# A change to a kernel

A Trainium2 kernel in raw Bass. Each change is traced through the code before it is run; then its result is given, and at the end why.

## The inputs

From the reference program:

~~~python
D_MODEL = 1024
BATCH = 1
SEQ = 1024
DEPTH = 2
DEC_BATCH = 8
DEC_SEQ = 4
PAST_LEN = 512
PAGE_SIZE = 128
N_MIXERS = 2
N_A_LAYERS = (DEPTH + 1) // 2
N_B_LAYERS = DEPTH // 2
N_HEADS = 8
HEAD_DIM = D_MODEL // N_HEADS
N_KV_HEADS = 2
GROUP = N_HEADS // N_KV_HEADS
IDX_HEADS = 8
IDX_DIM = 64
TOPK_MAX = 256
Q_BLOCK = 128
POOL_WINDOWS = (2, 4, 8, 16)
N_POOL_GROUPS = len(POOL_WINDOWS)
POOL_GROUP_DIM = D_MODEL // N_POOL_GROUPS
POOL_STATE = max(POOL_WINDOWS) - 1
D_FF = 4 * D_MODEL
RMS_EPS = 1e-6
Q_W = N_HEADS * HEAD_DIM
KV_W = N_KV_HEADS * HEAD_DIM
QI_W = IDX_HEADS * IDX_DIM
PROJ_SPLITS = (Q_W, Q_W + KV_W, Q_W + 2 * KV_W, Q_W + 2 * KV_W + QI_W, Q_W + 2 * KV_W + QI_W + IDX_DIM)
D_PROJ = Q_W + 2 * KV_W + QI_W + IDX_DIM + IDX_HEADS
kernel_name = 'dsa_pool_hybrid_step'
_drawn_inputs = setup_inputs
def setup_inputs(seed: int = 0) -> dict:
    key = jax.random.key(seed)
    ks = jax.random.split(key, 24)
    f32 = jnp.float32
    n_pages = PAST_LEN // PAGE_SIZE
    n_used = DEC_BATCH * n_pages
    n_pool = n_used + n_used // 4
    def nrm(k, shape, s):
        return jax.random.normal(k, shape, f32) * s
    page_table = jax.random.permutation(ks[6], n_pool)[:n_used].reshape(DEC_BATCH, n_pages).astype(jnp.int32)
    return {
        'x_prompt': nrm(ks[0], (BATCH, SEQ, D_MODEL), 1.0),
        'x_sample': nrm(ks[1], (DEC_BATCH, DEC_SEQ, D_MODEL), 1.0),
        'cache_k': nrm(ks[2], (N_A_LAYERS, n_pool, PAGE_SIZE, N_KV_HEADS, HEAD_DIM), 1.0),
        'cache_v': nrm(ks[3], (N_A_LAYERS, n_pool, PAGE_SIZE, N_KV_HEADS, HEAD_DIM), 1.0),
        'cache_kidx': nrm(ks[4], (N_A_LAYERS, n_pool, PAGE_SIZE, IDX_DIM), 1.0),
        'state_pool': nrm(ks[5], (N_B_LAYERS, DEC_BATCH, POOL_STATE, D_MODEL), 1.0),
        'page_table': page_table,
        'c_prompt': nrm(ks[7], (BATCH, D_MODEL), 1.0),
        'c_sample': nrm(ks[8], (DEC_BATCH, D_MODEL), 1.0),
        'norm_mix_g': 1.0 + nrm(ks[9], (DEPTH, D_MODEL), 0.05),
        'norm_ffn_g': 1.0 + nrm(ks[10], (DEPTH, D_MODEL), 0.05),
        'w_mod': nrm(ks[11], (DEPTH, D_MODEL, 6 * D_MODEL), 0.5 * D_MODEL ** -0.5),
        'b_mod': nrm(ks[12], (DEPTH, 6 * D_MODEL), 0.02),
        'dsa_w_in': nrm(ks[13], (N_A_LAYERS, D_MODEL, D_PROJ), D_MODEL ** -0.5),
        'dsa_w_o': nrm(ks[14], (N_A_LAYERS, N_HEADS * HEAD_DIM, D_MODEL), (N_HEADS * HEAD_DIM) ** -0.5),
        'pool_w': nrm(ks[15], (N_B_LAYERS, N_POOL_GROUPS, POOL_GROUP_DIM, POOL_GROUP_DIM), POOL_GROUP_DIM ** -0.5),
        'pool_scale': 1.0 + nrm(ks[16], (N_B_LAYERS, D_MODEL), 0.1),
        'w_up': nrm(ks[17], (DEPTH, D_MODEL, D_FF), D_MODEL ** -0.5),
        'w_down': nrm(ks[18], (DEPTH, D_FF, D_MODEL), D_FF ** -0.5),
        'final_norm_g': 1.0 + nrm(ks[19], (D_MODEL,), 0.05),
    }
def setup_inputs(seed=0):
    import zlib
    import numpy as np
    out = dict(_drawn_inputs(seed))
    spreads = {}
    factors = {}
    for name, (base, spread) in spreads.items():
        noise = np.random.default_rng([zlib.crc32(name.encode()), seed]).standard_normal(out[name].shape)
        drawn = base * np.exp(spread * noise) if base else spread * noise
        out[name] = __import__('jax').numpy.asarray(drawn.astype(out[name].dtype))
    for name, factor in factors.items():
        out[name] = (out[name] * factor).astype(out[name].dtype)
    return out
~~~

## The kernel

This version passes the check below. Parts that the changes do not touch are left out, as marked.

~~~python
from contextlib import ExitStack
import numpy as np
import concourse.bass as bass
from concourse import mybir
ALU = mybir.AluOpType
ACT = mybir.ActivationFunctionType
F32 = mybir.dt.float32
F32R = mybir.dt.float32r
I32 = mybir.dt.int32
D = 1024
SEQ = 1024
NB = 8
# ... lines 13 to 26 left out
P = 128
KT8 = D // P
NS = NB * DT
ROWS = SEQ + NS
NC = 3
CW = ROWS // NC
# ... lines 33 to 38 left out
SC_ATT = HD ** -0.5
SC_IDX = ID ** -0.5
# ... lines 41 to 51 left out
SR = 4
AHEAD = 3
FB = 8
# ... lines 55 to 58 left out
U_POOL = U_MLP0 + 8 * FB
# ... lines 60 to 63 left out
G_POOL = G_MLP0 + 24 * FB
G_MLP1 = G_POOL + 24
# ... lines 66 to 75 stand in the diff
    c[:, C_ID:C_ID + P] = np.eye(P)
# ... lines 77 to 82 stand in the diff
    for g in range(2):
        same = (b[None, :] == (j + 4 * g)[:, None]) & (u[None, :] == t[:, None])
        c[:, C_SEL + 32 * g:C_SEL + 32 * g + 32] = same
        c[0:NS, C_RB + 128 * g:C_RB + 128 * g + 128] = same.T
    c[0:NS, C_CMS:C_CMS + DT] = np.where(np.arange(DT)[None, :] <= u[:, None], 0.0, NEG)
# ... lines 88 to 107 left out
def hybrid_step(nc, x_prompt, x_sample, cache_k, cache_v, cache_kidx, state_pool, page_table, c_prompt, c_sample,
# ... lines 109 to 111 left out
    with ctx:
        top = [(nc.sbuf_base + 63) // 64 * 64]
        def at(name, shape, dt, offset):
            assert offset + 4 * int(np.prod(shape[1:])) <= nc.sbuf_usable_end, name
            return nc.alloc_sbuf_tensor_at(name, shape, dt, offset=offset)
        def sb(name, shape, dt=F32):
            offset = top[0]
            top[0] = (offset + 4 * int(np.prod(shape[1:])) + 31) // 32 * 32
            return at(name, shape, dt, offset)
        def region(start):
            here = [start]
            def put(name, shape, dt=F32):
                offset = here[0]
                here[0] = (offset + 4 * int(np.prod(shape[1:])) + 31) // 32 * 32
                return at(name, shape, dt, offset)
            return put
        cst = sb("cst", [P, C_ALL])
# ... lines 129 to 135 stand in the diff
        cand_f = cand[:, :].bitcast(F32)
        wiq = sb("wiq", [P, TILES, IH])
        x = sb("x", [P, KT8, ROWS])
        wraw = sb("wraw", [P, 2, UNIT])
        whi = sb("whi", [P, 2, UNIT], F32R)
        wlo = sb("wlo", [P, 2, UNIT], F32R)
        r1 = top[0]
        hhi = sb("hhi", [P, KT8, ROWS], F32R)
        hlo = sb("hlo", [P, KT8, ROWS], F32R)
# ... lines 145 to 153 left out
        put = region(r1)
        mraw = put("mraw", [P, 4, KT8, 256])
        xrow = put("xrow", [P, 4, D])
        sqx = put("sqx", [P, 2, KT8, P])
        vrow = put("vrow", [P, 2, P])
        crow = put("crow", [9, D])
# ... lines 160 to 166 stand in the diff
        n1 = hf.manual_sbuf_range[1]
        sq = put("sq", [P, 4, CW])
        acc = put("acc", [P, NC, CW])
# ... lines 170 to 175 left out
        put = region(s1)
        hidh = put("hidh", [P, 4, ROWS], F32R)
        hidl = put("hidl", [P, 4, ROWS], F32R)
        assert hidl.manual_sbuf_range[1] <= n1
        put = region(relu.manual_sbuf_range[0])
        hrow = put("hrow", [P, 2, SEQ])
# ... lines 182 to 190 stand in the diff
        put = region(r1)
        yrow = put("yrow", [P, 2, D])
        put = region(r1)
# ... lines 194 to 203 left out
        krow = put("krow", [P, 4, 328])
# ... lines 205 to 215 left out
        put = region(kpg.manual_sbuf_range[1])
        kts = put("kts", [P, 2, KV, PAST])
        junk_a = at("junk_a", [P, SEQ], F32, tie.manual_sbuf_range[0])
        junk_v = at("junk_v", [P, SEQ], F32, tie_run.manual_sbuf_range[0])
        mraw1 = [at(f"mraw1_{i}", [P, KT8, 256], F32, t.manual_sbuf_range[0]) for i, t in enumerate((wraw, whi, wlo))]
        put = region(kpg.manual_sbuf_range[0])
        vn = put("vn", [DT, NB, KW])
        mks = put("mks", [P, 2, SL])
# ... lines 224 to 230 stand in the diff
        assert vpg6.manual_sbuf_range[1] <= wi.manual_sbuf_range[1]
        vpg = [vpg2[:, b] for b in range(2)] + [vpg6[:, b] for b in range(NB - 2)]
        put = region(ssm.manual_sbuf_range[0])
# ... lines 234 to 238 left out
        def bank(i):
            return pair[i // 2][:, i % 2, :]
        def wide(i):
            return pair[i][:, :, :].rearrange("p a b -> p (a b)")
# ... lines 243 to 248 left out
        def ident_of(n):
            return cst[0:n, C_ID:C_ID + n]
        def sem(name):
            return ctx.enter_context(nc.semaphore(name))
# ... lines 253 to 256 left out
        gains_t, gains_done, crow_t, cexp_done, csil_done = (sem(n) for n in (
            "gains_t", "gains_done", "crow_t", "cexp_done", "csil_done"))
        xt_ready, xt_done = sem("xt_ready"), sem("xt_done")
        mod_mm, mod_row, mod_t, mod_done = sem("mod_mm"), sem("mod_row"), sem("mod_t"), sem("mod_done")
        hi_ready, lo_ready = sem("hi_ready"), sem("lo_ready")
        up_ready, up_empty = sem("up_ready"), sem("up_empty")
        down_ready, down_empty = sem("down_ready"), sem("down_empty")
# ... lines 264 to 268 left out
        t_ready, hh_ready, hs_done, hf_ready = sem("t_ready"), sem("hh_ready"), sem("hs_done"), sem("hf_ready")
        vchain, pchain = sem("vchain"), sem("pchain")
        vt_t, vr_done, kiwi_moved = sem("vt_t"), sem("vr_done"), sem("kiwi_moved")
        out_st = sem("out_st")
# ... lines 273 to 282 left out
        vpg_in = [sem(f"vpg_in{i}") for i in range(NB)]
# ... lines 284 to 292 left out
            "qk_ready", "neg_done", "exp_done", "rec_done", "prob_done"))
# ... lines 294 to 299 stand in the diff
        pool_st = sem("pool_st")
# ... lines 301 to 307 left out
        def chain(eng, ins, key, signal):
            eng.wait_ge(signal, signalled(ins, key, signal))
# ... lines 310 to 330 left out
        def mod1_landed(pe, n):
            pe.wait_ge(mraw1_in[MOD_SLOT[n]], 16 * MOD_SLOT[:n + 1].count(MOD_SLOT[n]))
# ... lines 333 to 344 stand in the diff
            dve.wait_ge(mod_t, n + 1)
            dve.tensor_tensor(mod[:, layer, 2 * m:2 * m + 2, :], src[:, 0:18].rearrange("p (a b) -> p a b", a=2),
# ... lines 347 to 361 left out
        def load_unit(sp, u, dst, src, first=False):
# ... lines 363 to 368 left out
        def split_unit_hi(act, u, slot, landed, free):
# ... lines 370 to 372 left out
            act.activation(whi[:, slot, :], wraw[:, slot, :], ACT.Copy).then_inc(hi_ready, 1)
        def split_unit_lo(pool, u, slot):
            pool.wait_ge(hi_ready, u + 1)
            pool.tensor_tensor(wlo[:, slot, :], wraw[:, slot, :], whi[:, slot, :], ALU.subtract).then_inc(lo_ready, 1)
# ... lines 377 to 386 left out
        def products(pe, out, slot, w, cols, ks, hi, lo, c, ready=None):
            wh = whi[:, slot, :].rearrange("p (k c) -> p k c", c=w)
            wl = wlo[:, slot, :].rearrange("p (k c) -> p k c", c=w)
            r = slice(c * CW, (c + 1) * CW)
            for n, (kw, kr) in enumerate(ks):
                if ready is not None:
                    ready(c, kr)
                a, b = wh[:, kw, cols], wl[:, kw, cols]
                pe.matmul(out, a, hi[:, kr, r], start=(n == 0), stop=False)
                pe.matmul(out, a, lo[:, kr, r], start=False, stop=False)
                last = pe.matmul(out, b, hi[:, kr, r], start=False, stop=(n == len(ks) - 1))
            return last
        def residual(dve, g, c, d, layer, gate, ps=None):
            dve.wait_ge(down_ready, g + 1)
            dve.wait_ge(down_empty, g)
            ps = bank(3 + c) if ps is None else ps
            n = CW if c < 2 else LASTP
            xs = x[:, d, c * CW:c * CW + n]
            ins = dve.scalar_tensor_tensor(out=xs, in0=ps[:, 0:n], scalar=mod[:, layer, gate + d, 0:1], in1=xs,
                                           op0=ALU.mult, op1=ALU.add)
            if c == 2:
                tmp = small[:, 32:64]
                dve.tensor_tensor(tmp.rearrange("p (b t) -> p b t", t=DT),
                                  ps[:, LASTP:CW].rearrange("p (b t) -> p b t", t=DT),
                                  mod[:, layer, gate + d, 1:9].unsqueeze(2).to_broadcast([P, NB, DT]),
                                  ALU.mult).then_inc(gated, 1)
                return True
            ins.then_inc(down_empty, 1)
            return False
# ... lines 416 to 531 left out
        with nc.Block() as block:
# ... lines 533 to 567 left out
            def _(pe):
# ... lines 569 to 574 left out
                pe.transpose(bank(7)[:, 0:48], vrow[0:48, 0, :], ident_of(48)).then_inc(gains_t, 1)
                pe.transpose(bank(7)[:, 128:224], vrow[0:96, 1, :], ident_of(96)).then_inc(gains_t, 1)
                pe.wait_ge(csil_done, 1)
                pe.wait_ge(gains_done, 2)
                def tile_of_x(i):
# ... lines 580 to 583 left out
                    for k in range(KT8):
                        ins = pe.transpose(wide(i % 2)[:, k * P:k * P + n], xrow[0:n, i % 4, k * P:(k + 1) * P],
                                           ident_of(n))
                    ins.then_inc(xt_ready, 1)
                def mod_turn(n):
# ... lines 589 to 602 stand in the diff
                pe.wait_ge(acc_done, TILES + 1)
                norm_tensor(pe, 0)
            @block.scalar
            def _(act):
                act.wait_ge(crow_t, 1)
                act.activation(cexp[:], bank(6)[:, 0:72], ACT.Exp, scale=-1.0).then_inc(cexp_done, 1)
                for i in range(TILES + 1):
                    act.wait_ge(xt_ready, i + 1)
                    n = P if i < TILES else NS
                    act.activation(x[:, :, i * P:i * P + n],
                                   wide(i % 2).rearrange("p (k c) -> p k c", k=KT8)[:, :, 0:n],
                                   ACT.Copy).then_inc(xt_done, 1)
# ... lines 615 to 628 left out
            @block.vector
            def _(dve):
# ... lines 631 to 638 stand in the diff
                dve.wait_ge(gains_done, 2)
                for n in range(NH):
# ... lines 641 to 647 stand in the diff
                dve.wait_ge(mod_done, NH)
                finish_mod(dve, 0, (0,))
        with nc.Block() as block:
            @block.sync
            def _(sp):
# ... lines 653 to 656 left out
                sp.wait_ge(down_empty, G_IN + 3 * (U_KIWI + 1))
# ... lines 658 to 661 left out
                sp.dma_start(v_p[0, 0].rearrange("(i p) g d -> p i (g d)", p=P), vr[:, 0:TILES, :]).then_inc(out_st, 16)
                sp.dma_start(v_s[0].rearrange("b t g d -> (b t) (g d)"), vr[0:NS, TILES, :]).then_inc(vs_st, 16)
                sp.wait_ge(out_st, 16)
                sp.wait_ge(vs_st, 16)
            @block.scalar
            def _(act):
# ... lines 668 to 670 left out
                def rows_of_v(s):
                    act.wait_ge(vt_t, s + 1)
                    g, i = divmod(s, 2)
                    if s < 4:
                        act.activation(vr[:, 4 * i:4 * i + 4, g * P:(g + 1) * P],
                                       bank(6 + s % 2).rearrange("p (i c) -> p i c", i=4), ACT.Copy).then_inc(vr_done, 1)
                    else:
                        g = s - 4
                        act.activation(vr[0:NS, TILES, g * P:(g + 1) * P], bank(6 + s % 2)[0:NS, 0:P],
                                       ACT.Copy).then_inc(vr_done, 1)
# ... lines 681 to 696 left out
            def _(pe):
# ... lines 698 to 712 left out
                for u, c in FIRST:
                    products(pe, turn_bank(u, c)[:, 0:CW], u, P, slice(0, P), [(k, k) for k in range(KT8)],
                             hhi, hlo, c, ready=norm_rows(pe, 0)).then_inc(down_ready, 1)
# ... lines 716 to 753 left out
        MOD_BANK = (7, 5)
        assert len(logit_list) == 10 * M_INDEX and 24 < M_SELECT <= BITS and 2 <= M_REST <= 3
        last_logit = {t: max(n for n, l in enumerate(logit_list) if l[0] == t) for t in IDX_TILES}
        with nc.Block() as block:
# ... lines 758 to 801 left out
            def _(pe):
                for i in range(TILES + 1):
# ... lines 804 to 810 left out
                    pe.transpose(o[0:n, KW + ID:KW + ID + IH], wi[0:IH, i * P:i * P + n],
                                 ident_of(IH)).then_inc(krow_t, 1)
                pe.wait_ge(krow_done, TILES + 1)
                pe.wait_ge(ki_rest, 1)
                def sample(b):
# ... lines 816 to 822 left out
                    if b >= 1:
# ... lines 824 to 829 left out
                        v = slice(DT * (a // 4), DT * (a // 4 + 1))
                        pe.matmul(pair[1][j:j + 32, 1, v], qis[:, a, :], ki2[0:ID, SEQ + DT * a:SEQ + DT * a + DT],
                                  start=True, stop=True).then_inc(logit_done, 1)
                def mod_half(m, half):
# ... lines 834 to 843 stand in the diff
                        continue
# ... lines 845 to 872 left out
            def _(act):
                def upper(j):
# ... lines 875 to 879 left out
                    act.activation(qa[0:ID, s], qi[0:ID, :, r], ACT.Copy).then_inc(q_upper, 1)
                    act.activation(moved[ID:P, s], qi[ID:P, :, r], ACT.Copy).then_inc(q_upper, 1)
                act.activation(ki_hi[:], ki2[:, 0:SEQ], ACT.Copy).then_inc(ki_upper, 1)
# ... lines 883 to 908 left out
                for g in range(2):
                    act.activation(ssm[:, g, 0:PAST], bank(2 + 2 * g), ACT.Relu, scale=SC_IDX)
                    act.activation(ssm[:, g, PAST:SL], bank(3)[:, DT * g:DT * (g + 1)], ACT.Relu,
                                   scale=SC_IDX).then_inc(srelu_done, 1)
            @block.vector
            def _(dve):
                def rest(j):
                    s, t = j % 2, IDX_TILES[j]
                    r = slice(t * P, (t + 1) * P)
                    for half, (upper, dst) in enumerate(((qa, moved), (moved, qb))):
# ... lines 919 to 923 left out
                        dve.tensor_tensor(dst[a, s], qi[a, :, r], upper[a, s], ALU.subtract).then_inc(q_rest, 1)
                dve.wait_ge(ki_upper, 1)
                dve.tensor_tensor(ki_lo[:], ki2[:, 0:SEQ], ki_hi[:], ALU.subtract).then_inc(ki_rest, 1)
                rest(0)
                rest(1)
                for h in range(0, IH, 2):
                    dve.tensor_copy(qis[:, :, h * DT:(h + 1) * DT],
                                    qi[0:ID, h // 2, SEQ:ROWS].rearrange("p (b t) -> p b t", t=DT)).then_inc(qprep, 1)
# ... lines 932 to 935 left out
                for i in range(TILES):
                    dve.wait_ge(krow_done, i + 1)
                    dve.tensor_copy(wiq[:, i, :], krow[:, i % 4, KW + ID:KW + ID + IH]).then_inc(krow_wi, 1)
# ... lines 939 to 947 left out
                for n, (t, h, c) in enumerate(logit_list):
# ... lines 949 to 960 left out
                    if n % 10 == 9:
                        m = n // 10
                        if m == 0:
                            dve.wait_ge(krow_st[0], 32 * ((TILES + 4) // 4))
# ... lines 965 to 972 stand in the diff
                        dve.wait_ge(lg_used, n + 1)
                        sc = score_of(t)[:, t * P:L]
                        dve.tensor_tensor(sc, sc, cst[:, C_CM:C_CM + P], ALU.add)
# ... lines 976 to 979 left out
                for g in range(2):
                    dve.tensor_tensor(wsel[:, g, :], bank(6)[:, 0:NS], cst[:, C_SEL + 32 * g:C_SEL + 32 * g + 32],
                                      ALU.mult).then_inc(wsel_done, 1)
# ... lines 983 to 986 left out
        with nc.Block() as block:
# ... lines 988 to 1005 left out
            def _(pe):
# ... lines 1007 to 1013 stand in the diff
                        for g in range(KV):
# ... lines 1015 to 1038 left out
                step = None
                for n in range(M_SELECT):
# ... lines 1041 to 1047 stand in the diff
                        step = sample(n // 3)
                    if n % 3 < 2 and n // 3 <= NB:
# ... lines 1050 to 1052 left out
            def _(act):
# ... lines 1054 to 1060 left out
                for n in range(BITS):
# ... lines 1062 to 1067 left out
                    if n % 3 == 0 and n // 3 < NB or n % 3 == 1 and n // 3 < NB:
# ... lines 1069 to 1072 left out
                        act.activation(kts[:, b % 2, g, :], bank(6), ACT.Copy).then_inc(kts_done, 1)
            @block.vector
            def _(dve):
# ... lines 1076 to 1097 left out
                def update(n, c, signal):
# ... lines 1099 to 1101 left out
                    dve.wait_ge(vchain, step)
# ... lines 1103 to 1105 left out
                    dve.wait_ge(vchain, step)
# ... lines 1107 to 1114 left out
                for n in range(BITS):
# ... lines 1116 to 1118 left out
                        next(late)
                    if n < M_SELECT:
# ... lines 1121 to 1127 stand in the diff
                    count(3 * n + 1, LATE_V[0])
                    dve.wait_ge(a_counted, 4 * n + 2)
# ... lines 1130 to 1186 left out
        with nc.Block() as block:
# ... lines 1188 to 1190 left out
            @block.tensor
# ... lines 1192 to 1203 stand in the diff
                    if g == 0:
# ... lines 1205 to 1248 left out
            def _(act):
# ... lines 1250 to 1253 left out
                for g in range(2):
                    act.wait_ge(spt_t, g + 1)
                    act.activation(pts[:, g, 0:PAGES, :], bank(2 + 2 * g).rearrange("p (n c) -> p n c", n=PAGES),
                                   ACT.Copy).then_inc(spt_done, 1)
                    act.activation(pts[0:DT, g, PAGES, :], bank(3 + 2 * g)[0:DT, 0:P], ACT.Copy).then_inc(spt_done, 1)
                for G in range(2):
                    act.wait_ge(spv_done, 4 * G + 4)
                    act.activation(srows[:, G, :], bank(G)[:, 0:KW], ACT.Copy).then_inc(srows_done, 1)
            @block.vector
            def _(dve):
                def step(n):
# ... lines 1265 to 1271 stand in the diff
                    dve.wait_ge(mk_mm, g + 1)
                    dve.tensor_copy(mks[:, g, :], wide(0)[:, 0:SL]).then_inc(mk_done, 1)
                make_mask(dve, S_COL)
                dve.memset(small[:, 16:17], 0.0).then_inc(smask_done, 1)
                for n in range(6):
# ... lines 1277 to 1282 left out
                    if n == 2:
                        dve.wait_ge(mk_done, 2)
                        for g in range(2):
# ... lines 1286 to 1289 left out
                            dve.tensor_scalar(small[:, 2 + g:3 + g], small[:, g:g + 1], -SC_ATT, None,
                                              ALU.mult).then_inc(sneg_done, 1)
                    if n == 3:
                        for g in range(2):
                            dve.wait_ge(sexp_done, g + 1)
                            chain(dve, dve.reciprocal(small[:, 6 + g:7 + g], small[:, 4 + g:5 + g]), "v", vchain)
                            dve.tensor_scalar(ssm[:, g, :], ssm[:, g, :], small[:, 6 + g:7 + g], None,
                                              ALU.mult).then_inc(sp_done, 1)
# ... lines 1298 to 1310 left out
        with nc.Block() as block:
# ... lines 1312 to 1360 left out
            def _(act):
# ... lines 1362 to 1373 left out
                for n in range(N + AHEAD):
                    if n < N:
                        L = P * (qk_list[n][0] + 1)
                        act.wait_ge(neg_done, n + 1)
                        act.activation(ss[:, n % SR, 0:L], ss[:, n % SR, 0:L], ACT.Exp,
                                       bias=small[:, 4 + n % SR:5 + n % SR],
                                       scale=SC_ATT, accum_out=small[:, 8 + n % SR:9 + n % SR]).then_inc(exp_done, 1)
# ... lines 1381 to 1426 left out
        with nc.Block() as block:
# ... lines 1428 to 1463 left out
            def _(pe):
                def row_parts(c, k):
                    pe.wait_ge(vlo, KT8 * c + k + 1)
                for p, (d, c) in enumerate(IN_TURN):
# ... lines 1468 to 1473 left out
                    products(pe, turn_bank(d, c)[:, 0:CW], u % 2, P, slice(0, P), [(k, k) for k in range(KT8)],
                             hhi, hlo, c, ready=row_parts if d < 2 else None).then_inc(down_ready, 1)
# ... lines 1476 to 1486 left out
        def mlp_block(layer, u0, g0, gates0):
# ... lines 1488 to 1495 left out
            with nc.Block() as block:
# ... lines 1497 to 1583 left out
                def _(pe):
                    def weights(i, k):
                        pe.wait_ge(hi_ready, i * 8 + (u0 + k + 1))
                        pe.wait_ge(lo_ready, i * 8 + (u0 + k + 1))
                    def steps(i, first):
# ... lines 1589 to 1599 left out
                        for m in range(KT8):
                            if m % 2 == 0:
                                weights(i, 4 + m // 2)
                            for c in range(NC):
                                if m == 0:
                                    pe.wait_ge(hid_ready, i * 12 + (h0 + 10 + c))
                                pe.wait_ge(down_empty, i * 24 + (g0 + 3 * m + c - 2))
# ... lines 1607 to 1616 left out
                def _(dve):
                    def steps(i, first=False):
                        for p, (f, c) in enumerate(order_first if first else order):
                            g = h0 + p
                            dve.wait_ge(up_empty, i * 12 + (g + 1))
                            dve.tensor_tensor(squ[:, p % 3, :], relu[:, p % 3, :], relu[:, p % 3, :],
                                              ALU.mult).then_inc(hid_square, 1)
                            dve.wait_ge(square_done, i * 12 + (g + 1))
                            dve.wait_ge(hid_square, i * 12 + (g + 1))
                            dve.tensor_tensor(hidl[:, f, c * CW:(c + 1) * CW], squ[:, p % 3, :],
                                              hidh[:, f, c * CW:(c + 1) * CW], ALU.subtract).then_inc(hid_ready, 1)
                        for m in range(KT8):
                            for c in range(NC):
                                if residual_at(i, 24, g0 + 3 * m + c, c, m):
                                    dve.wait_ge(gated, i * 8 + (gates0 + m + 1))
                                    xs = x[:, m, SEQ:ROWS]
                                    dve.tensor_tensor(xs, xs, small[:, 32:64], ALU.add).then_inc(down_empty, 1)
                    def residual_at(i, per, g, c, d):
                        return residual(dve, i * per + g, c, d, layer, 40)
                    split_rows_vector(dve, n_in, layer, 24)
                    steps(0, True)
# ... lines 1638 to 1643 stand in the diff
                sp.dma_start(pool_s[0][:, 0:PS - DT, :], state_pool[0][:, DT:PS, :]).then_inc(pool_st, 16)
                sp.wait_ge(hs_in, 1)
                for b in range(NB):
                    sp.dma_start(pool_s[0, b, PS - DT:PS, :], hrow_s[b * DT:(b + 1) * DT, :]).then_inc(pool_st, 16)
                for k in range(2):
# ... lines 1649 to 1656 stand in the diff
                    act.wait_ge(hd_t, d + 1)
                    if d >= 2:
                        act.wait_ge(band_mm, d - 1)
# ... lines 1660 to 1666 stand in the diff
                for s in range(KT8 + 5):
                    if s < KT8:
# ... lines 1669 to 1683 stand in the diff
                    if 2 <= s < KT8 + 2:
                        upper(s - 2)
                    if s == KT8 + 2:
                        act.wait_ge(pstate_t, 1)
                        act.activation(hrow_p[:], wide(0)[0:PS, :], ACT.Copy).then_inc(pstate_done, 1)
                    if s >= 5:
                        for c in range(NC):
                            act.wait_ge(down_empty, G_POOL + 3 * (s - 5) + c + 1)
# ... lines 1692 to 1697 stand in the diff
                    add_squares(pool, 3, d)
            @block.tensor
            def _(pe):
                def rows_of(d):
                    pe.wait_ge(hf_ready, d + 1)
                    if d >= 1:
                        pe.wait_ge(hd_in, d)
                    for i in range(TILES):
                        ins = pe.transpose(wide(0)[:, i * P:(i + 1) * P], hf[:, d, i * P:(i + 1) * P], ident)
                    ins.then_inc(hd_t, 1)
                def windows(d):
                    pe.wait_ge(hd_in, d + 1)
# ... lines 1710 to 1719 stand in the diff
                        h = hrow[:, d % 2, i * P:(i + 1) * P]
                        ins = pe.matmul(o[:, i * P:i * P + n], h, band[:, first:first + n], start=(i == 0),
# ... lines 1722 to 1726 left out
                def sample_windows():
                    pe.wait_ge(hs_in, 1)
# ... lines 1729 to 1739 stand in the diff
                    a = d // 4
                    u = U_POOL + a
                    if d % 4 == 0:
                        pe.wait_ge(hi_ready, u + 1)
                        pe.wait_ge(lo_ready, u + 1)
                    if d % 2 == 0:
                        pe.wait_ge(vlo, 24 + d + 2)
                    if d == 0:
# ... lines 1748 to 1776 stand in the diff
            @block.vector
# ... lines 1778 to 1803 stand in the diff
                        add_up(s - 4)
# ... lines 1805 to 1807 left out
        with nc.Block() as block:
            @block.tensor
            def _(pe):
                norm_spread(pe, 4)
                for i in range(TILES + 1):
                    n = P if i < TILES else NS
                    pe.wait_ge(hf_ready, KT8 + i + 1)
# ... lines 1815 to 1820 left out
            def _(dve):
                norm_diagonals(dve, 4)
                for i in range(TILES + 1):
# ... lines 1824 to 1828 left out
                    ins.then_inc(hf_ready, 1)
            @block.scalar
            def _(act):
                norm_root(act, 4)
                for i in range(TILES + 1):
# ... lines 1834 to 1837 left out
                    act.activation(yrow[0:n, i % 2, :], wide(i % 2)[0:n, :], ACT.Copy).then_inc(y_copied, 1)
# ... lines 1839 to 1887 left out
~~~

## The check

Each version is built for the chip and then run in the instruction-level simulator with its race detector on. The run must end, and the outputs must be finite and agree with the reference within bounds. A version can fail by a data race, a semaphore race, a deadlock, NaN or inf, wrong values, a read of memory that it has not written, or a refusal by the build. The simulator fills memory that was never written with NaN and refuses most reads of bytes that still belong to an earlier tile.

## Change 1, to the kernel above

~~~diff
--- before.py
+++ after.py
@@ -66,10 +66,13 @@
 C_ID, C_CM, C_ONE, C_EH, C_SEL, C_RB, C_CMS, C_INV = 0, 128, 256, 260, 388, 452, 708, 712
 C_K = C_INV + 64
 C_1 = C_K + 35
-C_ALL = C_1 + P
+C_FOLD = C_1 + P
+C_ALL = C_FOLD + 9
 BW = P + 16
 B_G, B_0, B_S, B_N = 0, 4 * BW, 8 * BW, 8 * BW + 4 * NS
 B_ALL = B_N + 4 * NS
+MG = 4
+MGW = P // MG
 def constants():
     c = np.zeros((P, C_ALL + B_ALL), np.float32)
     i = np.arange(P)
@@ -77,6 +80,8 @@
     c[:, C_CM:C_CM + P] = np.where(i[None, :] <= i[:, None], 0.0, NEG)
     c[:, C_ONE:C_ONE + 1] = 1.0 / D
     c[:, C_1:C_1 + P] = 1.0
+    for g in range(MG):
+        c[MGW * g:MGW * g + 9, C_FOLD:C_FOLD + 9] = np.eye(9)
     j, h, t = i // 32, (i % 32) // DT, i % DT
     c[0:IH, C_EH:C_EH + P] = np.arange(IH)[:, None] == h[None, :]
     b, u = np.arange(NS) // DT, np.arange(NS) % DT
@@ -129,7 +134,7 @@
         mod = sb("mod", [P, 2, NVEC, 9])
         gains = sb("gains", [P, 48])
         small = sb("small", [P, 64])
-        csil = sb("csil", [P, KT8, 9])
+        csil = sb("csil", [P, KT8, MGW])
         bmod = sb("bmod", [P, 2 * NVEC])
         cnt, k2, kk, sgn, few = (sb(n, [P, 7]) for n in ("cnt", "k2", "kk", "sgn", "few"))
         flip, cand = sb("flip", [P, 7], I32), sb("cand", [P, 7], I32)
@@ -160,7 +165,7 @@
         cexp = put("cexp", [P, KT8 * 9])
         csum = put("csum", [P, KT8 * 9])
         crec = put("crec", [P, KT8 * 9])
-        mrow = put("mrow", [9, 2, 256])
+        mrow = put("mrow", [P, 2, 256])
         assert mrow.manual_sbuf_range[1] <= s1
         put = region(s1)
         hf = put("hf", [P, KT8, ROWS])
@@ -182,9 +187,9 @@
         assert hrow.manual_sbuf_range[1] <= squ.manual_sbuf_range[1]
         put = region(squ.manual_sbuf_range[1])
         band = put("band", [P, B_ALL])
-        hrow_s = put("hrow_s", [NS, D])
         hrow_p = at("hrow_p", [PS, D], F32, hrow.manual_sbuf_range[0])
         srow = put("srow", [NB * PS, D])
+        hrow_s = at("hrow_s", [P, D], F32, hlo.manual_sbuf_range[0] + 7 * 4 * ROWS)
         root_sb = at("root_sb", [P, SEQ], F32, hlo.manual_sbuf_range[0] + 5 * 4 * ROWS)
         tt2 = at("tt2", [P, 2, SEQ], F32, diag.manual_sbuf_range[0])
         assert tt2.manual_sbuf_range[1] <= tt.manual_sbuf_range[1]
@@ -224,7 +229,7 @@
         pts = put("pts", [P, 2, PAGES + 1, P])
         assert kts.manual_sbuf_range[1] <= pts.manual_sbuf_range[1]
         vpg2 = put("vpg2", [P, 2, PAGES, KW])
-        mrow1 = put("mrow1", [9, 2, 256])
+        mrow1 = put("mrow1", [P, 2, 256])
         srows = put("srows", [P, 2, KW])
         assert srows.manual_sbuf_range[1] <= s1
         vpg6 = at("vpg6", [P, NB - 2, PAGES, KW], F32, qi.manual_sbuf_range[0])
@@ -294,6 +299,7 @@
         p_t, p_copied, pv_ready, pv_empty = sem("p_t"), sem("p_copied"), sem("pv_ready"), sem("pv_empty")
         split_hi, vlo, gated, lo_done = sem("split_hi"), sem("vlo"), sem("gated"), sem("lo_done")
         root_copied, hs_ready, hs_t, hs_in = sem("root_copied"), sem("hs_ready"), sem("hs_t"), sem("hs_in")
+        hs_zero = sem("hs_zero")
         hd_t, hd_in, band_mm, pooled_hi = sem("hd_t"), sem("hd_in"), sem("band_mm"), sem("pooled_hi")
         sband_mm, spooled_hi, spooled_lo = sem("sband_mm"), sem("spooled_hi"), sem("spooled_lo")
         srow_in, band_in, pstate_t, pstate_done = sem("srow_in"), sem("band_in"), sem("pstate_t"), sem("pstate_done")
@@ -333,12 +339,15 @@
             return mraw1[MOD_SLOT[n]]
         def mod_product(pe, out, weights, ks=range(KT8)):
             for k in ks:
-                ins = pe.matmul(out, csil[:, k, :], weights[:, k, :], start=(k == 0), stop=(k == KT8 - 1))
+                g = k % MG
+                ins = pe.matmul(out[MGW * g:MGW * (g + 1), 0:256], csil[:, k, :], weights[:, k, :], start=(k < MG),
+                                stop=(k >= KT8 - MG))
             if k == KT8 - 1:
                 ins.then_inc(mod_mm, 1)
         def mod_turns(pe, out, rows):
             for a in range(2):
-                ins = pe.transpose(out[:, 9 * a:9 * a + 9], rows[:, a * P:(a + 1) * P], ident_of(9))
+                ins = pe.matmul(out[:, 9 * a:9 * a + 9], rows[:, a * P:(a + 1) * P], cst[:, C_FOLD:C_FOLD + 9],
+                                start=True, stop=True)
             ins.then_inc(mod_t, 1)
         def mod_bias(dve, n, src):
             layer, m = MOD_LIST[n]
@@ -589,14 +598,14 @@
                     pe.wait_ge(mod_row, n + 1)
                     if n >= 2:
                         pe.wait_ge(mod_done, n - 1)
-                    mod_turns(pe, bank(6 + n % 2), mrow[0:9, n % 2, :])
+                    mod_turns(pe, bank(6 + n % 2), mrow[:, n % 2, :])
                 for n in range(TILES + 1):
                     tile_of_x(n)
                     if n < NH:
                         pe.wait_ge(mraw_in[n % 4], 16 * (n // 4 + 1))
                         if n >= 2:
                             pe.wait_ge(mod_row, n - 1)
-                        mod_product(pe, bank(4 + n % 2)[0:9, 0:256], mraw[:, n % 4])
+                        mod_product(pe, bank(4 + n % 2), mraw[:, n % 4])
                     if 1 <= n <= NH:
                         mod_turn(n - 1)
                 pe.wait_ge(xt_done, TILES + 1)
@@ -631,8 +640,9 @@
                 dve.wait_ge(cexp_done, 1)
                 chain(dve, dve.tensor_scalar(csum[:], cexp[:], 1.0, None, ALU.add), "v", vchain)
                 chain(dve, dve.reciprocal(crec[:], csum[:]), "v", vchain)
-                dve.tensor_tensor(csil[:].rearrange("p k b -> p (k b)"), bank(6)[:, 0:72], crec[:],
-                                  ALU.mult).then_inc(csil_done, 1)
+                chain(dve, dve.memset(csil[:], 0.0), "v", vchain)
+                eight = lambda v: v.rearrange("p (k b) -> p k b", k=KT8)
+                dve.tensor_tensor(csil[:, :, 0:9], eight(bank(6)[:, 0:72]), eight(crec[:]), ALU.mult).then_inc(csil_done, 1)
                 dve.wait_ge(gains_t, 2)
                 dve.tensor_copy(gains[:], bank(7)[:, 0:48]).then_inc(gains_done, 1)
                 dve.tensor_copy(bmod[:], bank(7)[:, 128:224]).then_inc(gains_done, 1)
@@ -641,7 +651,7 @@
                     dve.wait_ge(mod_mm, n + 1)
                     if n >= 2:
                         dve.wait_ge(mod_t, n - 1)
-                    dve.tensor_copy(mrow[0:9, n % 2, :], bank(4 + n % 2)[0:9, 0:256]).then_inc(mod_row, 1)
+                    dve.tensor_copy(mrow[:, n % 2, :], bank(4 + n % 2)[:, 0:256]).then_inc(mod_row, 1)
                     if n >= 1:
                         mod_bias(dve, n - 1, bank(6 + (n - 1) % 2))
                 mod_bias(dve, NH - 1, bank(6 + (NH - 1) % 2))
@@ -834,10 +844,10 @@
                     if half == 0 and m >= 2:
                         pe.wait_ge(mod_done, M_FIRST + m - 1)
                     weights = mod1_landed(pe, m)
-                    mod_product(pe, bank(MOD_BANK[m % 2])[0:9, 0:256], weights, range(4 * half, 4 * half + 4))
+                    mod_product(pe, bank(MOD_BANK[m % 2]), weights, range(4 * half, 4 * half + 4))
                 def mod_turn(m):
                     pe.wait_ge(mod_row, M_FIRST + m + 1)
-                    mod_turns(pe, bank(MOD_BANK[m % 2])[:, 256:512], krow[0:9, 0, 0:256])
+                    mod_turns(pe, bank(MOD_BANK[m % 2])[:, 256:512], krow[:, 0, 0:256])
                 for kind, n in index_steps:
                     if kind == "sample":
                         sample(n)
@@ -965,8 +975,8 @@
                         else:
                             dve.wait_ge(mod_t, M_FIRST + m)
                         dve.wait_ge(mod_mm, M_FIRST + m + 1)
-                        dve.tensor_copy(krow[0:9, 0, 0:256],
-                                        bank(MOD_BANK[m % 2])[0:9, 0:256]).then_inc(mod_row, 1)
+                        dve.tensor_copy(krow[:, 0, 0:256],
+                                        bank(MOD_BANK[m % 2])[:, 0:256]).then_inc(mod_row, 1)
                     if n % 10 == 5 and n > 10:
                         mod_bias(dve, M_FIRST + n // 10 - 1, bank(MOD_BANK[(n // 10 - 1) % 2])[:, 256:512])
                     if n == last_logit[t]:
@@ -1007,7 +1017,7 @@
                 def mod_turn(n):
                     pe.wait_ge(mod_row, m1 + n + 1)
                     pe.wait_ge(mod_done, m1 + n)
-                    mod_turns(pe, bank(7), mrow1[0:9, n % 2, :])
+                    mod_turns(pe, bank(7), mrow1[:, n % 2, :])
                 def sample(b):
                     if b < NB:
                         pe.wait_ge(kpg_in[b % 2], 16 * PAGES * (b // 2 + 1))
@@ -1041,7 +1051,7 @@
                     weights = mod1_landed(pe, M_INDEX + n)
                     if n >= 2:
                         pe.wait_ge(mod_row, m1 + n - 1)
-                    mod_product(pe, bank(n % 2)[0:9, 0:256], weights)
+                    mod_product(pe, bank(n % 2), weights)
                     if n >= 1:
                         mod_turn(n - 1)
                     if n % 3 == 0 and n // 3 <= NB:
@@ -1121,7 +1131,7 @@
                         dve.wait_ge(mod_mm, m1 + n + 1)
                         if n >= 2:
                             dve.wait_ge(mod_t, m1 + n - 1)
-                        dve.tensor_copy(mrow1[0:9, n % 2, :], bank(n % 2)[0:9, 0:256]).then_inc(mod_row, 1)
+                        dve.tensor_copy(mrow1[:, n % 2, :], bank(n % 2)[:, 0:256]).then_inc(mod_row, 1)
                     if n:
                         next(late)
                     dve.wait_ge(cand_late, n + 1)
@@ -1192,12 +1202,12 @@
             def _(pe):
                 def turn(n):
                     pe.wait_ge(mod_row, m0 + n + 1)
-                    mod_turns(pe, bank(6 + n % 2)[:, 256:512], mrow1[0:9, n % 2, :])
+                    mod_turns(pe, bank(6 + n % 2)[:, 256:512], mrow1[:, n % 2, :])
                 def step(n):
                     weights = mod1_landed(pe, M_INDEX + M_SELECT + n)
                     if n >= 2:
                         pe.wait_ge(mod_done, m0 + n - 1)
-                    mod_product(pe, bank(6 + n % 2)[0:9, 0:256], weights)
+                    mod_product(pe, bank(6 + n % 2), weights)
                     if n >= 1:
                         turn(n - 1)
                 def mask(g):
@@ -1265,7 +1275,7 @@
                     dve.wait_ge(mod_mm, m0 + n + 1)
                     if n >= 2:
                         dve.wait_ge(mod_t, m0 + n - 1)
-                    dve.tensor_copy(mrow1[0:9, n % 2, :], bank(6 + n % 2)[0:9, 0:256]).then_inc(mod_row, 1)
+                    dve.tensor_copy(mrow1[:, n % 2, :], bank(6 + n % 2)[:, 0:256]).then_inc(mod_row, 1)
                     if n >= 1:
                         mod_bias(dve, m0 + n - 1, bank(6 + (n - 1) % 2)[:, 256:512])
                 def take_mask(g):
@@ -1638,6 +1648,10 @@
                     with dve.Fori(1, FB) as i:
                         steps(i)
         mlp_block(0, U_MLP0, G_MLP0, KT8)
+        def pooled_in(d):
+            return wide(3 if d % 2 == 0 else 1)
+        def mixed_in(d, c):
+            return bank(4 + (3 * d + c) % 2)
         with nc.Block() as block:
             @block.sync
             def _(sp):
@@ -1649,8 +1663,9 @@
                     load_unit(sp, U_MLP1 + k, raw8((U_MLP1 + k) % 2), w_up[1, :, k * P:(k + 1) * P].rearrange(
                         "(k p) c -> p k c", p=P))
                 sp.wait_ge(pstate_done, 1)
-                sp.dma_start(pool_p[0, 0], hrow_p[:]).then_inc(pool_st, 16)
-                sp.wait_ge(pool_st, 16 * (NB + 2))
+                sp.dma_start(pool_p[0, 0], hrow_p[:]).then_inc(out_st, 16)
+                sp.wait_ge(pool_st, 16 * (NB + 1))
+                sp.wait_ge(out_st, 32)
             @block.scalar
             def _(act):
                 def rows_in(d):
@@ -1660,7 +1675,7 @@
                     act.activation(hrow[:, d % 2, :], wide(0), ACT.Copy).then_inc(hd_in, 1)
                 def upper(d):
                     act.wait_ge(band_mm, d + 1)
-                    act.activation(hhi[:, d, 0:SEQ], wide(3), ACT.Copy).then_inc(pooled_hi, 1)
+                    act.activation(hhi[:, d, 0:SEQ], pooled_in(d), ACT.Copy).then_inc(pooled_hi, 1)
                 norm_root(act, 2)
                 act.wait_ge(root_mm, (TILES + 1) * 3)
                 act.activation(root_sb[:], wide(3), ACT.Copy).then_inc(root_copied, 1)
@@ -1669,15 +1684,16 @@
                         act.wait_ge(t_ready, 50 + s + 1)
                         act.activation(hf[:, s, 0:SEQ], tt2[:, s % 2, :], ACT.Identity,
                                        bias=mod[:, 1, s:s + 1, 0]).then_inc(hf_ready, 1)
-                    if s == 0:
+                    if s == 1:
                         act.wait_ge(hs_t, 1)
-                        act.activation(hrow_s[:], wide(1)[0:NS, :], ACT.Copy).then_inc(hs_in, 1)
-                    if s in (1, 2):
-                        u = U_POOL + s - 1
+                        act.wait_ge(hs_zero, 1)
+                        act.activation(hrow_s[0:NS, :], wide(1)[0:NS, :], ACT.Copy).then_inc(hs_in, 1)
+                    if s in (2, 3):
+                        u = U_POOL + s - 2
                         split_unit_hi(act, u, u % 2, raw_count(u), (down_ready, G_POOL))
-                    if s == 2:
+                    if s == 3:
                         act.wait_ge(sband_mm, 1)
-                        act.activation(hhi[:, :, SEQ:ROWS], bank(2)[:, 0:KT8 * NS].rearrange("p (k c) -> p k c", k=KT8),
+                        act.activation(hhi[:, :, SEQ:ROWS], bank(4)[:, 0:KT8 * NS].rearrange("p (k c) -> p k c", k=KT8),
                                        ACT.Copy).then_inc(spooled_hi, 1)
                     if 1 <= s <= KT8:
                         rows_in(s - 1)
@@ -1692,6 +1708,7 @@
                             square(act, 3, s - 5, c)
             @block.gpsimd
             def _(pool):
+                pool.memset(hrow_s[:], 0.0).then_inc(hs_zero, 1)
                 for a in range(2):
                     split_unit_lo(pool, U_POOL + a, (U_POOL + a) % 2)
                 for d in range(1, KT8):
@@ -1710,10 +1727,12 @@
                     if d == 0:
                         pe.wait_ge(band_in, 16)
                         pe.wait_ge(root_copied, 1)
+                    elif d == 1:
+                        pe.wait_ge(hs_in, 1)
                     else:
-                        pe.wait_ge(pooled_hi, d)
-                        pe.wait_ge(vlo, 24 + d)
-                    o = wide(3)
+                        pe.wait_ge(pooled_hi, d - 1)
+                        pe.wait_ge(vlo, 24 + d - 1)
+                    o = pooled_in(d)
                     for i in range(TILES):
                         first = (B_0 if i == 0 else B_G) + BW * (d // 2)
                         n = BW if i % 4 < 3 else P
@@ -1729,11 +1748,11 @@
                     pe.wait_ge(srow_in, 16)
                     pe.wait_ge(band_in, 16)
                     for d in range(KT8):
-                        o = bank(2)[:, d * NS:(d + 1) * NS]
+                        o = bank(4)[:, d * NS:(d + 1) * NS]
                         g = NS * (d // 2)
                         pe.matmul(o, srow[:, d * P:(d + 1) * P], band[0:NB * PS, B_S + g:B_S + g + NS], start=True,
                                   stop=False)
-                        ins = pe.matmul(o, hrow_s[:, d * P:(d + 1) * P], band[0:NS, B_N + g:B_N + g + NS], start=False,
+                        ins = pe.matmul(o, hrow_s[:, d * P:(d + 1) * P], band[:, B_N + g:B_N + g + NS], start=False,
                                         stop=True)
                     ins.then_inc(sband_mm, 1)
                 def mixed(d):
@@ -1748,29 +1767,29 @@
                         pe.wait_ge(spooled_lo, 1)
                     gl, m = divmod(d - 4 * a, 2)
                     for c in range(NC):
-                        pe.wait_ge(down_empty, G_POOL + 3 * d + c - 2)
-                        products(pe, bank(3 + c)[:, 0:CW], u % 2, 256, slice(m * P, (m + 1) * P),
+                        pe.wait_ge(down_empty, G_POOL + 3 * d + c - 1)
+                        products(pe, mixed_in(d, c)[:, 0:CW], u % 2, 256, slice(m * P, (m + 1) * P),
                                  [(2 * gl + k, d // 2 * 2 + k) for k in range(2)], hhi, hlo,
                                  c).then_inc(down_ready, 1)
                 norm_spread(pe, 2)
+                rows_of(0)
                 pe.wait_ge(hs_ready, 1)
                 for k in range(KT8):
                     ins = pe.transpose(wide(1)[0:NS, k * P:(k + 1) * P], hf[:, k, SEQ:ROWS], ident)
                 ins.then_inc(hs_t, 1)
-                rows_of(0)
-                sample_windows()
                 for d in range(KT8):
                     if d + 1 < KT8:
                         rows_of(d + 1)
                     windows(d)
+                    if d == 0:
+                        sample_windows()
                     if d == KT8 - 1:
                         pe.wait_ge(hd_in, KT8)
                         for k in range(KT8):
                             ins = pe.transpose(wide(0)[0:PS, k * P:(k + 1) * P], hf[:, k, SEQ - PS:SEQ], ident)
                         ins.then_inc(pstate_t, 1)
-                    if d in (2, 4, 6):
+                    if d >= 2:
                         mixed(d - 2)
-                        mixed(d - 1)
                 mixed(KT8 - 2)
                 mixed(KT8 - 1)
                 norm_tensor(pe, 3)
@@ -1778,26 +1797,33 @@
             def _(dve):
                 def lower(d):
                     dve.wait_ge(pooled_hi, d + 1)
-                    dve.tensor_tensor(hlo[:, d, 0:SEQ], wide(3), hhi[:, d, 0:SEQ], ALU.subtract).then_inc(vlo, 1)
+                    dve.tensor_tensor(hlo[:, d, 0:SEQ], pooled_in(d), hhi[:, d, 0:SEQ], ALU.subtract).then_inc(vlo, 1)
                 def add_up(d):
                     for c in range(NC):
-                        if residual(dve, G_POOL + 3 * d + c, c, d, 1, 16):
+                        if residual(dve, G_POOL + 3 * d + c, c, d, 1, 16, mixed_in(d, c)):
                             residual_end(dve, 72 + d + 1, d)
+                def scale(d):
+                    if d >= 2:
+                        dve.wait_ge(hf_ready, d - 1)
+                    dve.scalar_tensor_tensor(out=tt2[:, d % 2, :], in0=x[:, d, 0:SEQ], scalar=mod[:, 1, 8 + d, 0:1],
+                                             in1=root_sb[:], op0=ALU.mult, op1=ALU.mult).then_inc(t_ready, 1)
                 norm_diagonals(dve, 2)
+                dve.wait_ge(root_copied, 1)
+                scale(0)
                 sample_scaled(dve, 2, 1, 0, hf[:, :, SEQ:ROWS]).then_inc(hs_ready, 1)
-                dve.wait_ge(root_copied, 1)
-                for s in range(KT8 + 2):
-                    if s < KT8:
-                        if s >= 2:
-                            dve.wait_ge(hf_ready, s - 1)
-                        dve.scalar_tensor_tensor(out=tt2[:, s % 2, :], in0=x[:, s, 0:SEQ], scalar=mod[:, 1, 8 + s, 0:1],
-                                                 in1=root_sb[:], op0=ALU.mult, op1=ALU.mult).then_inc(t_ready, 1)
+                scale(1)
+                for s in range(1, KT8 + 2):
+                    if s + 1 < KT8:
+                        scale(s + 1)
+                    if s == KT8 - 1:
+                        dve.wait_ge(hf_ready, KT8)
+                    if s == KT8 + 1:
+                        dve.wait_ge(pool_st, 16 * (NB + 1))
+                        dve.wait_ge(sband_mm, 1)
                     if s == 3:
                         dve.wait_ge(spooled_hi, 1)
-                        dve.tensor_tensor(hlo[:, :, SEQ:ROWS], bank(2)[:, 0:KT8 * NS].rearrange("p (k c) -> p k c", k=KT8),
+                        dve.tensor_tensor(hlo[:, :, SEQ:ROWS], bank(4)[:, 0:KT8 * NS].rearrange("p (k c) -> p k c", k=KT8),
                                           hhi[:, :, SEQ:ROWS], ALU.subtract).then_inc(spooled_lo, 1)
-                    if s == KT8:
-                        dve.wait_ge(hf_ready, KT8)
                     if 2 <= s:
                         lower(s - 2)
                     if s >= 4:
~~~

### Trace

1. Hunks in order.
   - Constants: `C_FOLD` and 9 columns added to `cst`; `MG=4`, `MGW=32`. Four stacked `eye(9)` at partitions 0, 32, 64, 96.
   - `csil` becomes [P,8,32].
   - `mrow`, `mrow1` become 128 partitions.
   - `hrow_s` moves from after `band` into `hlo` row 7, as [P,D]; `srow` slides down.
   - New semaphore `hs_zero`.
   - `mod_product`: four column groups. `mod_turns`: a folding matmul.
   - `csil` is memset and then written in part.
   - All mod callers (four blocks): full banks and 128-row copies.
   - Pool block: `pooled_in` alternates `wide(3)` and `wide(1)`, `mixed_in` alternates banks 4 and 5, the sample bank goes 2→4, and `hrow_p` counts on `out_st`. ACT, PE and DVE orders shift.

2. Constants. C_K=712+64=776, C_1=811, C_FOLD=939, C_ALL=948. The array is C_ALL+B_ALL wide, so the band columns shift with the name. `c[32g:32g+9, ...] = np.eye(9)`: row 32g+i selects i. All of `cst` is defined, zeros elsewhere.

3. Space. `cst` grows 36 B and `csil` grows 8·23·4=736 B per partition. `mrow`, `mrow1` and `krow` keep their per-partition bytes, and one region loses 4096 B. The total cannot be formed from the printed lines.

4. `mod_product`. Does the second start clear the first group's bits? k=0..3 start in `out[0:32]`, `[32:64]`, `[64:96]`, `[96:128]`; k=4..7 add and stop in the same quadrants. The Trainium skill on PSUM makes a zero region one bank by the 32-partition quadrants written, so four open groups in four quadrants do not disturb each other. M=32 at start partition 96 resembles the untouched `pair[1][j:j+32, 1, v]`. `csil[:, k, :]` has 32 columns, so every row of each quadrant is written.

5. Are columns 9..31 of `csil` defined? `chain(dve, dve.memset(csil[:], 0.0), "v", vchain)` waits for the memset before the `tensor_tensor` writes 0:9. `crec` was chained earlier. One PSUM input only (bank 6). Defined, and finite.

6. `mod_turns`: K=128, M=128, N=9, out[m,i]=Σ_g rows[32g+i,m]. That is the sum of the four partial sums, equal to the old product's transpose. Rows 9..31 of a group are zero and meet zero weights. All 128 rows of `mrow` are written by `tensor_copy(mrow[:, n % 2, :], ...)` before `mod_row`.

7. Index block: the turn in `[:,256:512]` of bank 7 or 5 has start=True and clears the whole bank's bits. Can it fall between the two halves of a product in the same bank? Half 0 of m≥2 waits `mod_done >= M_FIRST+m-1`, so the bias of m-2 is finished, and turn m waits `mod_row`, hence product m's copy. For m=2 the wait is M_FIRST+1. No interleaving.

8. `krow[:, 0, 0:256]` now overwrites 128 rows of slot 0. Store reads of tiles 0, 4 and 8 must be over: `krow_st[0]` at 32·3=96 covers two stores for each of three uses, all partitions. The `wiq` reads are of columns from KW+ID up, outside 0:256.

9. Select block: banks 0/1 product, bank 7 turn. Product n waits `mod_row m1+n-1`, i.e. copy n-2 done. Late block: product n in bank 6+n%2 waits `mod_done m0+n-1`, so turn n-2 has been read. Both hold with four quadrants as with one.

10. `hrow_s` bytes: `hlo` row 7 starts at 7·4224; 4096 B is exactly `hlo[:,7,0:1024]`. The sample lower part goes to `hlo[:, :, SEQ:ROWS]`, disjoint. Pool memsets 128 rows, `hs_zero`; ACT waits it and `hs_t`, writes rows 0:32, `hs_in`. PE and SP wait `hs_in`. Rows 32..127 are zero, and the matching `band` rows come from the zero-filled constant array.

11. When is row 7 overwritten? `lower(7)` at s=9, after `pool_st >= 16*(NB+1)`=144 and `sband_mm`. `pool_st` now receives only 1+8=9 transfers, 144 in all, so the wait needs every one; `hrow_p` went to `out_st` precisely outside that count. `out_st` was 16 after `v_p`; 32 follows here. Its use in left-out lines is not visible.

12. `root_sb` is row 5. `scale(7)` runs at s=6; at s=7 DVE waits `hf_ready` 8, then `lower(5)` writes row 5. `scale(d)` waits `hf_ready d-1` before reusing a `tt2` slot: d=2 waits 1, right.

13. `rows_of(0)` now precedes the `hs_ready` wait and `scale(0)` precedes `sample_scaled`. `rows_of(0)` writes banks 0/1. Which bank `sample_scaled` reads is left out. `t_ready` 51 is still `scale(0)`, as the sample instruction signals `hs_ready`.

14. PSUM reuse in `windows`. d=0: `root_copied`. d=1: `hs_in`, so ACT has read `wide(1)`. d=2: `pooled_hi` 1 and `vlo` 25, both readers of `wide(3)` done. d=7: `pooled_hi` 6, `vlo` 30, i.e. `lower(5)`. Matches alternation by two.

15. Banks 4/5: j=3d+c uses 4+j%2 and waits `down_empty G_POOL+j-1`, which means residual j-2 is done. `mixed(0)` also waits `spooled_lo`, after `spooled_hi`, so the bank 4 sample data is consumed. `residual(..., mixed_in(d, c))` reads the same bank.

16. Deadlock at the start. ACT s=1 waits `hs_t`: PE needs `hf_ready` 1 and `hs_ready`, given by `scale(0)` and the sample step. ACT s=3 waits `sband_mm`, which PE issues after `windows(0)`; that needs `hd_in` 1 (ACT s=1), and the preceding `rows_of(1)` needs `hf_ready` 2. DVE s=3 then gets `spooled_hi`.

17. Middle. PE d=2: `windows(2)` signals `band_mm` 3 before `mixed(0)`, which needs `vlo` 26 from DVE s=3 `lower(1)`; `upper(1)` needs `band_mm` 2, already given. PE d=4: `mixed(2)` c=2 needs `add_up(2)` c=0 at DVE s=6, after `lower(4)`, after `upper(4)` at ACT s=6, needing `band_mm` 5 from `windows(4)` before that mix.

18. End. DVE s=7 waits `hf_ready` 8: ACT s=7 begins after `add_up(1)` (DVE s=5). `mixed(4)` at d=6 needs `vlo` 30 (`lower(5)`, s=7), fed by `band_mm` 6. `lower(7)` needs `pooled_hi` 8 from ACT s=9, `band_mm` 8 before `mixed(5)`. `mixed(6)` needs `vlo` 32 from s=9. No cycle; the SP stores feeding `pool_st` come before its unit loads.

19. Weighing. No printed line produces a fault. The riskiest access is `hrow_s` over `hlo` row 7, closed by `dve.wait_ge(pool_st, 16 * (NB + 1))` with `sband_mm`. Open, but only in unseen lines: the sample root's bank, `out_st` later, and the space total. The forecast is a pass.

Verdict before the run: it passes the check (chance of passing: 72 in 100).

### Result

The version passed the check. It also gave the right result on a Trainium2 chip.

## Why change 1 passed

A near version failed with a semaphore race:

~~~text
SemaphoreRace: SP (I-12692) increments semaphore 244:pool_st from 144 to 160 and is not ordered after DVE (I-13460)'s wait for it >= 144, which can be met by SP (I-12675) (incremented it to 16), SP (I-12677) (incremented it to 32), SP (I-12678) (incremented it to 48), SP (I-12679) (incremented it to 64), SP (I-12680) (incremented it to 80), SP (I-12681) (incremented it to 96), SP (I-12682) (incremented it to 112), SP (I-12683) (incremented it to 128), SP (I-12684) (incremented it to 144) and also by SP (I-12677) (incremented it to 32), SP (I-12678) (incremented it to 48), SP (I-12679) (incremented it to 64), SP (I-12680) (incremented it to 80), SP (I-12681) (incremented it to 96), SP (I-1268 [cut]
~~~

From that version to this one:

~~~diff
--- before.py
+++ after.py
@@ -1664,6 +1664,7 @@
                         "(k p) c -> p k c", p=P))
                 sp.wait_ge(pstate_done, 1)
-                sp.dma_start(pool_p[0, 0], hrow_p[:]).then_inc(pool_st, 16)
-                sp.wait_ge(pool_st, 16 * (NB + 2))
+                sp.dma_start(pool_p[0, 0], hrow_p[:]).then_inc(out_st, 16)
+                sp.wait_ge(pool_st, 16 * (NB + 1))
+                sp.wait_ge(out_st, 32)
             @block.scalar
             def _(act):
~~~

The easiest place to break is `hrow_s`, now laid over row 7 of `hlo`. SP's stores and the sample matmuls read those bytes, and `lower(7)` overwrites them at s=9. DVE guards that write with `dve.wait_ge(pool_st, 16 * (NB + 1))`, that is 144, and `dve.wait_ge(sband_mm, 1)`.

The count is sound only if no other transfer can help reach 144. Here `pool_st` gets one state copy and eight row stores, 9·16=144, so the wait needs them all. The store of `hrow_p` counts on `out_st`, which SP awaits at 32.

In the near version that store also incremented `pool_st`, for 160 in all. SP issues it after `pstate_done`, which does not follow DVE's wait, and without first waiting for the nine counted transfers. The message reports this: I-12692, by count that store (the tenth on the semaphore), raises `pool_st` from 144 to 160 "and is not ordered after DVE (I-13460)'s wait for it >= 144". Its increments could stand in for a row store still reading `hrow_s`.

The rule comes from the message. The Trainium skill's DMA page agrees: when DMAs in flight share a semaphore, a later one's increments can satisfy a wait before an earlier one has landed. Damage from the near version on a chip is not run.

The trace in hindsight. The forecast was right. Step 11 decided it: nine transfers, 144 in all, with `hrow_p` moved to `out_st`; the near version's message confirms that reason. Step 19 named the same access as riskiest. Steps 3, 11 and 13 left the space total, later use of `out_st` and the bank read by `sample_scaled` to lines left out; the pass settles these for the checker. Step 8's two stores per use were inferred from the factor 32, and step 10's zero `band` rows from the zero-filled array, since the lines that fill them are left out. The correct chip run is one observed result and proves no ordering.

To carry over. When a change adds a wait on a semaphore that several DMAs increment, so that a buffer can be reused, list every increment that is ordered neither after that wait nor after the increments it counts, and check that the awaited count needs all of the transfers being waited for.
